# A change to a kernel

A Trainium2 kernel in Tile for eight cores. Each change is traced through the code before it is run; then its result is given, and at the end why.

## The inputs

From the reference program:

~~~python
D_MODEL = 2048
BATCH = 1
SEQ = 256
DEPTH = 2
N_MEM = 256
GRID_W = 64
HEAD_DIM = 128
MIX_WIDTH = D_MODEL
MEM_HEADS = 4
MEM_WIDTH = MEM_HEADS * HEAD_DIM
TOK_WIDTH = MIX_WIDTH - MEM_WIDTH
CHUNK = 128
A_GROUPS = TOK_WIDTH // HEAD_DIM
A_GROUP_DIM = HEAD_DIM
Q_HEADS = TOK_WIDTH // HEAD_DIM
KV_HEADS = 4
Q_PER_KV = Q_HEADS // KV_HEADS
KV_WIDTH = KV_HEADS * HEAD_DIM
Q_BLOCK = 128
ROPE_THETA = 10000.0
ROPE_PAIRS = HEAD_DIM // 4
D_FF = ((8 * D_MODEL // 3 + 255) // 256) * 256
N_MIXERS = 2
N_A = (DEPTH + 1) // 2
N_B = DEPTH // 2
EPS = 1e-6
kernel_name = "hybrid_gmlp_axial_gqa_memory_encoder"
_drawn_inputs = setup_float32
def setup_float32(seed: int = 0) -> dict:
    key = jax.random.key(0)
    ks = jax.random.split(key, 20)
    f32 = jnp.float32
    def nrm(k, shape, fan_in):
        return jax.random.normal(k, shape, f32) * (fan_in ** -0.5)
    def gain(k, shape):
        return 1.0 + 0.02 * jax.random.normal(k, shape, f32)
    return {
        "x": jax.random.normal(ks[0], (BATCH, SEQ, D_MODEL), f32),
        "mem": jax.random.normal(ks[1], (BATCH, N_MEM, D_MODEL), f32),
        "g_mix": gain(ks[2], (DEPTH, D_MODEL)),
        "g_ffn": gain(ks[3], (DEPTH, D_MODEL)),
        "w_in_a": nrm(ks[4], (N_A, D_MODEL, 2 * TOK_WIDTH + MEM_WIDTH), D_MODEL),
        "g_v_a": gain(ks[5], (N_A, TOK_WIDTH)),
        "w_spatial": nrm(ks[6], (N_A, A_GROUPS, CHUNK, CHUNK), CHUNK),
        "b_spatial": 0.02 * jax.random.normal(ks[7], (N_A, A_GROUPS, CHUNK), f32),
        "w_in_b": nrm(ks[8], (N_B, D_MODEL, TOK_WIDTH + 2 * KV_WIDTH + MEM_WIDTH), D_MODEL),
        "g_q_b": gain(ks[9], (N_B, HEAD_DIM)),
        "g_k_b": gain(ks[10], (N_B, HEAD_DIM)),
        "g_mem": gain(ks[11], (DEPTH, D_MODEL)),
        "w_mem_kv": nrm(ks[12], (DEPTH, D_MODEL, 2 * MEM_WIDTH), D_MODEL),
        "g_mq": gain(ks[13], (DEPTH, HEAD_DIM)),
        "g_mk": gain(ks[14], (DEPTH, HEAD_DIM)),
        "w_out": nrm(ks[15], (DEPTH, MIX_WIDTH, D_MODEL), MIX_WIDTH),
        "w_gate_up": nrm(ks[16], (DEPTH, D_MODEL, 2 * D_FF), D_MODEL),
        "w_down": nrm(ks[17], (DEPTH, D_FF, D_MODEL), D_FF),
    }
def setup_float32(seed=0):
    import zlib
    import numpy as np
    out = dict(_drawn_inputs(seed))
    spreads = {}
    factors = {'g_mix': 3.162,
     'g_ffn': 3.025,
     'g_v_a': 4.681,
     'b_spatial': 4.845,
     'g_q_b': 8.0,
     'g_k_b': 8.0,
     'g_mem': 8.0,
     'g_mq': 8.0,
     'g_mk': 8.0}
    for name, (base, spread) in spreads.items():
        noise = np.random.default_rng([zlib.crc32(name.encode()), seed]).standard_normal(out[name].shape)
        drawn = base * np.exp(spread * noise) if base else spread * noise
        out[name] = __import__('jax').numpy.asarray(drawn.astype(out[name].dtype))
    for name, factor in factors.items():
        out[name] = (out[name] * factor).astype(out[name].dtype)
    return out
def setup_inputs():
    return {k: jnp.asarray(v).astype(jnp.bfloat16) for k, v in setup_float32(0).items()}
~~~

## The kernel

This version passes the check below. Parts that the changes do not touch are left out, as marked.

~~~python
import numpy as np
import concourse.bass as bass
from concourse import mybir
from concourse.masks import make_identity
AX = ("core_a", "core_b", "hbm")
GROUPS = [list(range(8))]
BF = mybir.dt.bfloat16
F32 = mybir.dt.float32
H = mybir.dt.float16
AF = mybir.ActivationFunctionType
ALU = mybir.AluOpType
EPS = 1e-6
# ... lines 13 to 38 left out
def kernel(tc, ins, outs):
    nc = tc.nc
    out = outs[0]
    ve, se, te, gp = nc.vector, nc.scalar, nc.tensor, nc.gpsimd
    pid = nc.sync.partition_id()
    j = nc.sync.snap(pid // 2)
    par = nc.sync.snap(pid % 2)
    vpid = nc.vector.partition_id()
    vj = nc.vector.snap(vpid // 2)
    vpar = nc.vector.snap(vpid % 2)
    vp64 = nc.vector.snap(vpar * 64)
    vp128 = nc.vector.snap(vpar * 128)
    vp256 = nc.vector.snap(vpar * 256)
    vq256 = nc.vector.snap(256 - vp256)
    with (
# ... lines 54 to 56 left out
        tc.psum_pool(name="mm", bufs=5) as mmp,
        tc.psum_pool(name="tr", bufs=3) as trp,
        tc.manual_schedule(),
    ):
        def mm(name="mm"):
            return mmp.tile([128, 512], F32, name=name, tag="mm")
        def tr(cols=512, dt=H):
            return trp.tile([128, cols], dt, name="tr", tag="tr")
        paced = []
        held = []
        def hold(ins):
            held.append(ins)
        def wload(out, in_, us=None):
            d = nc.sync.dma_start(out=out, in_=in_)
            if us is None:
                us = 2.0 / 333e3
                for v in out.shape:
                    us *= v
                if 2 * out.shape[-1] < 512:
                    us *= 2
            start = paced[-1][1] if paced else 0.0
            for (_, e, prev) in reversed(paced):
                if e <= start - PACE_US:
                    tc.add_manual_dep(d.ins, prev.ins.name, DEP, reason="pace")
                    break
            while held:
                tc.add_manual_dep(d.ins, held.pop().ins.name, DEP, reason="hold")
            paced.append((start, start + us, d))
            return d
# ... lines 86 to 93 left out
        def warm(func):
            se.activation(out=act_warm[:], in_=act_warm[:], func=func)
        warm(AF.Gelu)
        rows_f = cp.tile([4, 128], BF, name="rows_f")
        nc.scalar.dma_start(out=rows_f[:], in_=ins["g_ffn"].rearrange("l (k p) -> (l k) p", p=128))
        rows_m = cp.tile([4, 128], BF, name="rows_m")
        nc.scalar.dma_start(out=rows_m[:], in_=ins["g_mem"].rearrange("l (k p) -> (l k) p", p=128))
        rows_q = cp.tile([4, 128], BF, name="rows_q")
        nc.scalar.dma_start(out=rows_q[0:2, :], in_=ins["g_mq"][:, :])
        nc.scalar.dma_start(out=rows_q[2:4, :], in_=ins["g_mk"][:, :])
        def kview(w):
            return w.rearrange("(k p) c -> p k c", p=128)
        wa = kview(ins["w_in_a"][0])
        w_in_a = wp.tile([128, 16, 640], BF, name="w_in_a", tag="w_in", bufs=1)
        def load_in_a(k0, k1):
            for (o, n, off) in ((0, 256, pid * 192), (256, 256, pid * 192 + 1536), (512, 128, j * 128 + 3072)):
                d = wload(w_in_a[:, k0:k1, o:o + n], wa[:, k0:k1, bass.ds(off, n)])
# ... lines 111 to 121 stand in the diff
                wload(t[:, i, :], ins["w_mem_kv"][l][128 * i:128 * i + 128, :])
            return t
        w_kv = [load_kv(0), None]
        def load_wout(l):
            t = wp.tile([128, 16, 256], BF, name=f"w_out{l}", tag="w_out", bufs=1)
            v = t[:].rearrange("p (r s) c -> p r s c", s=2)
            w = ins["w_out"][l]
            if l == 0:
                tok = w[0:1536, :].rearrange("(r s) c -> s r c", s=192)
                for r in (0, 4):
                    wload(v[:, r:r + 4, 0, :], tok[0:128, r:r + 4])
                wload(v[0:64, :, 1, :], tok[128:192])
                wload(t[64:128].rearrange("p (r s) c -> p r s c", s=2)[:, :, 1, :], w[1536:2048, :].rearrange("(r p) c -> p r c", p=64))
            else:
                v4 = t[:].rearrange("p (j g) c -> p j g c", g=4)
                tok = w[0:1536, :].rearrange("(j g p) c -> p j g c", g=3, p=128)
                for i in range(4):
                    wload(v4[:, i, 0:3, :], tok[:, i])
                wload(v4[:, :, 3, :], w[1536:2048, :].rearrange("(j p) c -> p j c", p=128))
                return t
            return t
        def load_gu(l, ci, gi, kh, ks=(0, 4)):
            src = kview(ins["w_gate_up"][l])
            o, n = CH[ci]
            t = gu[l].get((ci, kh, gi)) or wp.tile([128, 8, 384], BF, name=f"gu{l}_{ci}{gi}{kh}", tag="gu", bufs=7)
            for k in ks:
                wload(t[:, k:k + 4, 0:n], src[:, 8 * kh + k:8 * kh + k + 4, bass.ds(pid * FL + (gi * FF + o), n)])
            gu[l][ci, kh, gi] = t
        GU = [(ci, gi, kh) for ci in range(2) for gi in range(2) for kh in range(2)]
        def load_wd(l):
            src = ins["w_down"][l].rearrange("(r f) c -> f r c", f=FL)
            ts = []
            for i, (o, n) in enumerate(FT):
                t = wp.tile([128, 8, 256], BF, name=f"wd{l}_{i}", tag="wd", bufs=6)
                for r in (0, 4):
                    wload(t[0:n, r:r + 4, :], src[o:o + n, r:r + 4, :])
# ... lines 158 to 161 left out
        ident_h = cp.tile([128, 128], H, name="ident_h")
        ve.tensor_copy(out=ident_h[:], in_=ident[:])
        ident_f = cp.tile([128, 128], F32, name="ident_f")
        ve.tensor_copy(out=ident_f[:], in_=ident[:])
# ... lines 166 to 171 left out
        eps_t = cp.tile([128, 1], F32, name="eps_t")
        ve.memset(eps_t[:], EPS)
        wk = cp.tile([128, 512], BF, name="wk")
        gp.memset(wk[:], 0.5)
        def keep(n):
            p = mm()
            for _ in range(n):
                te.matmul(p[:], lhsT=ident[:], rhs=wk[:], start=True, stop=True)
        def power(o, s, w):
            gp.tensor_tensor(out=o, in0=s, in1=neghalf[:, 0:w], op=ALU.pow)
        def sum8(o, in_, n):
            jk = ap.tile([128, 8], F32, name="jk8", bufs=2)
            ve.tensor_tensor_reduce(out=jk[:], in0=in_, in1=ones8[:], scale=1.0 / n, scalar=EPS, op0=ALU.mult, op1=ALU.add,
                                    accum_out=o)
        evx0 = ap.tile([128, 2, 8, 129], F32, name="evx0")
        evx = [[evx0[:, h] for h in range(2)], [ap.tile([128, 8, 129], F32, name=f"evx1{h}") for h in range(2)]]
        evm = [ap.tile([128, 8, 128], F32, name=f"evm{h}") for h in range(2)]
        eva = [[ap.tile([128, 8, 384], H, name=f"eva{h}{ci}") for ci in range(2)] for h in range(2)]
        evmix = [e[0][:].rearrange("p r f -> p (r f)")[:, 0:2048].rearrange("p (r f) -> p r f", r=8) for e in eva]
# ... lines 191 to 197 left out
        with tc.collective(replica_groups=GROUPS, shared_outs=shared, sems=29) as cc:
# ... lines 199 to 212 left out
            def xtile(ev, kt):
                R, i = divmod(kt, 2)
# ... lines 215 to 218 left out
            def own_stats(own, h, pay_t):
                junk = ap.tile([128, 256], BF, name="junk", bufs=2)
# ... lines 221 to 235 left out
            for h in range(2):
                for jt in range(2):
                    last = ve.tensor_scalar(out=pays[h][1][:, 128 * jt:128 * jt + 128], in0=xp[h][:, 128 * jt:128 * jt + 128],
# ... lines 239 to 256 left out
            for h in range(2):
                junk = ap.tile([128, 256], BF, name="junk", bufs=2)
                se.activation(out=junk[:], in_=m_own[:, h, :], func=AF.Square, accum_out=mss[:, h:h + 1])
            for i in range(2):
                se.activation(out=mgT[:, 1, i, :], in_=mT[:, 256 * i:256 * i + 256], func=AF.Copy, scale=gM[:, 2 + i:3 + i])
            def mem_kv(l, h, between=None):
                pk = ap.tile([128, 8, 128], F32, name="pk", tag="pd", bufs=2)
                pq = pk[:].bitcast(H).rearrange("p (j q) c -> p j q c", q=2)
                ps = [mm(), mm()]
                for n in range(2):
                    for i in range(2):
                        te.matmul(ps[n][:], lhsT=mgT[:, l, i, 128 * h:128 * h + 128], rhs=w_kv[l][:, i, 512 * n:512 * n + 512],
# ... lines 269 to 277 left out
                se.activation(out=pq[:, :, 1, 0:128], in_=k4, func=AF.Copy)
                if l == 1:
                    v4 = ps[1][:].rearrange("p (j c) -> p j c", j=4)
                    ve.tensor_copy(out=pq[:, :, 0, 128:256], in_=v4)
                    se.activation(out=pq[:, :, 1, 128:256], in_=v4, func=AF.Copy)
# ... lines 283 to 286 left out
                else:
                    se.activation(out=pq[:, :, :, 128:192], in_=v4, func=AF.Copy)
                return pk
            def mem_send(l, h, pk):
                n = 128 if l else 97
                bcast(evm[h][:, :, 0:n], pk[:, :, 0:n], "rearrange")
            for h in range(2):
                mem_send(0, h, mem_kv(0, h))
            for h in range(2):
                se.activation(out=xT[:, :, 128 * h:128 * h + 128], in_=xp[h][:, 0:256].rearrange("p (a b) -> p a b", a=2),
                              func=AF.Copy)
            gcomb = cp.tile([128, 2], F32, name="gcomb")
            p = tr(512, BF)
            te.transpose(p[:, 0:4], rows_q[:], ident[0:4, 0:4])
            te.transpose(p[:, 4:8], rows_f[:], ident[0:4, 0:4])
# ... lines 302 to 304 left out
            ve.tensor_tensor(out=gcomb[:], in0=gqk_m[:, 0:2], in1=gqk_m[:, 2:4], op=ALU.mult)
# ... lines 306 to 309 left out
            g0 = nc.sync.snap(pid * 3 // 2)
            g1 = nc.sync.snap(g0 + par)
            wsp = cp.tile([128, 3, 128], BF, name="wsp")
            gts = ins["w_spatial"][0].rearrange("g t s -> t g s")
            nc.sync.dma_start(out=wsp[:, 0:3:2, :], in_=gts[:, bass.ds(g0, 2), :])
            nc.sync.dma_start(out=wsp[:, 1, :], in_=gts[:, bass.ds(g1, 1), :])
            brow = cp.tile([2, 128], BF, name="brow")
            nc.sync.dma_start(out=brow[:], in_=ins["b_spatial"][0][bass.ds(g0, 2), :])
            rows_v = cp.tile([1, 192], BF, name="rows_v")
            nc.sync.dma_start(out=rows_v[:], in_=ins["g_v_a"][0][bass.ds(pid * 192, 192)].rearrange("(o f) -> o f", o=1))
            ind_d = nc.inline_tensor(np.repeat(np.eye(2, dtype=np.float32), 128, axis=1), name="ind2")
            ind_f = cp.tile([2, 192], F32, name="ind_f")
            nc.sync.dma_start(out=ind_f[:], in_=ind_d[:, bass.ds(par * 64, 192)])
# ... lines 323 to 329 stand in the diff
            gqk = cp.tile([128, 2, 128], BF, name="gqk")
            rtab = cp.tile([128, 3, 2, 2, 128], H, name="rtab")
            gu = [{}, {}]
# ... lines 333 to 340 stand in the diff
                if jt == 0:
                    state["pay"] = payload()
                    state["sq"] = ap.tile([128, 2, 128], BF, name="sq", bufs=2)
                pay_t, pay = state["pay"]
                xs = xT[:, jt, 128 * h:128 * h + 128]
                ve.tensor_tensor(out=xs, in0=xs, in1=src, op=ALU.add)
                se.activation(out=state["sq"][:, jt, :], in_=xs, func=AF.Square)
                last = ve.tensor_scalar(out=pay[:, 128 * jt:128 * jt + 128], in0=xs,
                                        scalar1=gT[:, gcol + jt:gcol + jt + 1], scalar2=None, op0=ALU.mult)
                def fin():
                    p = tr(2, F32)
                    for i in range(2):
                        te.matmul(p[:, 0:1], lhsT=state["sq"][:, i, :], rhs=ones[:], start=(i == 0), stop=(i == 1))
                    c = se.activation(out=pay_t[:, 128:129], in_=p[:, 0:1], func=AF.Copy)
                    bcast(ev, pay_t)
# ... lines 356 to 370 stand in the diff
                for h in range(2):
                    se.activation(out=junk[:, 0:128], in_=p[:, 256 * h:256 * h + 128], func=AF.Square, scale=rmem[h][1][:],
                                  accum_out=ss[:, h:h + 1])
                se.activation(out=ss[:], in_=ss[:], func=AF.Identity, bias=eps_t[:])
                power(ss[:], ss[:], 2)
                for h in range(2):
                    se.activation(out=vm[:, h, :], in_=p[:, 256 * h + 128:256 * h + 2 * nc_], func=AF.Copy, scale=rmem[h][0][:])
                return p, ss, vm
            def mem_keys(l, p, ss):
                kh = ap.tile([128, 2, 128], H, name="kmh", bufs=1)
                for h in range(2):
                    ve.tensor_scalar(out=kh[:, h, :], in0=p[:, 256 * h:256 * h + 128], scalar1=rmem[h][0][:],
                                     scalar2=ss[:, h:h + 1], op0=ALU.mult, op1=ALU.mult)
                return kh
            def mem_keys_t(l, kh):
                kmT = ap.tile([128, 2, 128], H, name="kmT", bufs=2)
                t = tr()
                for h in range(2):
                    te.transpose(t[:, 128 * h:128 * h + 128], kh[:, h, :], ident_h[:])
                ve.tensor_scalar(out=kmT[:].rearrange("p a b -> p (a b)"), in0=t[:, 0:256], scalar1=gcomb[:, l:l + 1],
                                 scalar2=None, op0=ALU.mult)
                return kmT
            def probs(parts, scs, n):
                sm = ap.tile([128, n], F32, name=f"sm{n}", bufs=2)
                nb = ap.tile([128, n], F32, name=f"nb{n}", bufs=2)
                prs = []
                i = 0
                for s, k in parts:
                    ve.tensor_reduce(out=nb[:, i:i + k], in_=s.rearrange("p (a b) -> p a b", a=k),
                                     axis=mybir.AxisListType.X, op=ALU.max)
                    ve.scalar_tensor_tensor(out=nb[:, i:i + k], in0=nb[:, i:i + k], scalar=-1.0, in1=scs[:, i:i + k],
                                            op0=ALU.mult, op1=ALU.mult)
                    for q in range(k):
                        pr = ap.tile([128, 256], H, name="pr", bufs=4)
                        se.activation(out=pr[:], in_=s[:, 256 * q:256 * q + 256], func=AF.Exp, scale=scs[:, i:i + 1],
                                      bias=nb[:, i:i + 1], accum_out=sm[:, i:i + 1])
                        prs.append(pr)
                        i += 1
                return prs, sm
            def norm_diag(sm, i):
                dg = ap.tile([128, 128], H, name="dg", bufs=4)
                ve.tensor_scalar(out=dg[:], in0=ident_h[:], scalar1=sm[:, i:i + 1], scalar2=None, op0=ALU.mult)
                return dg
            def out_proj(l, h, gcol, other=None, oat=12):
                state = {}
                for jt in range(2):
                    p = mm()
                    for kt in range(16):
                        R, i = divmod(kt, 2)
                        if other and (jt, kt) == (0, oat):
                            other()
                        te.matmul(p[:, 0:128], lhsT=w_out[l][:, kt, 128 * jt:128 * jt + 128],
                                  rhs=evmix[h][:, R, 128 * i:128 * i + 128], start=(kt == 0), stop=(kt == 15))
                    last = send_x(h, jt, state, gcol, evx[1][h], p[:, 0:128])
                return last
            def gate_up(l, ci, h, ev, r, between=None):
                n = CH[ci][1]
                ps = [mm(), mm()]
                for gi in range(2):
                    if gi and between:
                        between()
                    for kt in range(16):
                        te.matmul(ps[gi][:, 0:n], lhsT=xtile(ev, kt), rhs=gu[l][ci, kt // 8, gi][:, kt % 8, 0:n],
                                  start=(kt == 0), stop=(kt == 15))
                s = ap.tile([128, 384], H, name="s", tag="pd", bufs=2)
                a = ap.tile([128, 384], H, name="a", bufs=2)
# ... lines 437 to 498 left out
            kmT = mem_keys_t(0, kh)
# ... lines 500 to 502 left out
            for h in range(2):
# ... lines 504 to 506 left out
                junk = ap.tile([128, 256], BF, name="junk", bufs=2)
                se.activation(out=junk[:, 0:192], in_=v[:], func=AF.Square, accum_out=sv[:])
                bcast(evrv[h], sv)
                vg.append(v)
            for h in range(2):
                u = ap.tile([128, 192], H, name="ub", bufs=2)
                se.activation(out=u[:], in_=zp[h][:, 0:192], func=AF.Gelu, scale=rx[h][0][:])
                ub.append(u)
            warm(AF.Exp)
            keep(4)
            t = tr()
            for h in range(2):
                ve.tensor_scalar(out=qb[:, h, :], in0=zq[h][:, 0:128], scalar1=rx[h][1][:], scalar2=None, op0=ALU.mult)
                te.transpose(t[:, 128 * h:128 * h + 128], qb[:, h, :], ident_h[:])
            qT0 = ap.tile([128, 2, 128], H, name="qT0")
            ve.tensor_copy(out=qT0[:].rearrange("p a b -> p (a b)"), in_=t[:, 0:256])
            junk = ap.tile([128, 128], BF, name="junkv", bufs=1)
            for h in range(2):
                ve.tensor_tensor_reduce(out=junk[:], in0=qb[:, h, :], in1=qb[:, h, :], scale=1.0, scalar=EPS,
                                        op0=ALU.mult, op1=ALU.add, accum_out=ssq[:, h:h + 1])
            power(ssq[:], ssq[:], 2)
            s = mm()
            for h in range(2):
                te.matmul(s[:, 256 * h:256 * h + 256], lhsT=qT0[:, h, :], rhs=kmT[:].rearrange("p a b -> p (a b)"),
                          start=True, stop=True)
            tus = []
            for h in range(2):
                t = tr()
                te.transpose(t[:, 0:128], ub[h][:, 0:128], ident_h[:])
                te.transpose(t[0:64, 128:256], ub[h][:, 128:192], ident_h[:])
                tus.append(t)
            pv = mm()
            te.matmul(pv[:, 0:192], lhsT=row1[:], rhs=rows_v[:], start=True, stop=True)
            keep(6)
            scq = ssq
            prs, sm = probs([(s[:], 2)], scq, 2)
            for h in range(2):
                t = ap.tile([128, 192], F32, name="vg", tag="red", bufs=2)
                ve.tensor_tensor(out=t[:], in0=vg[h][:], in1=pv[:, 0:192], op=ALU.mult)
                vg[h] = t
            uT = []
            for h in range(2):
                t = tus[h]
                u = ap.tile([128, 256], H, name="uT", bufs=2)
# ... lines 551 to 553 left out
            mp = [ap.tile([128, 256], H, name="mp", bufs=2) for h in range(2)]
# ... lines 555 to 557 left out
                sum8(rv[:], evrv[h][:, :, 0], 1536)
                power(rv[:], rv[:], 1)
                rvs.append(rv)
            ve.reciprocal(out=sm[:], in_=sm[:])
            keep(3)
            pTp = tr(512, F32)
            for h in range(2):
                dg = norm_diag(sm, h)
                for kc in range(2):
                    te.matmul(pTp[:, 256 * h + 128 * kc:256 * h + 128 * kc + 128], lhsT=prs[h][:, 128 * kc:128 * kc + 128],
                              rhs=dg[:], start=True, stop=True)
            vns = []
            for h in range(2):
                vn = ap.tile([128, 192], H, name="vn", bufs=2)
                ve.tensor_scalar(out=vn[:], in0=vg[h][:], scalar1=rvs[h][:], scalar2=None, op0=ALU.mult)
                vns.append(vn)
            pT = ap.tile([128, 4, 128], H, name="pT2", tag="pT3", bufs=2)
            se.activation(out=pT[:].rearrange("p a b -> p (a b)"), in_=pTp[:], func=AF.Copy)
            for h in range(2):
                p = mm()
                for b in range(3):
                    lo, co = (64, 0) if b == 1 else (0, 64 * b)
                    o = p[lo:lo + 64, co:co + 128]
                    te.matmul(o, lhsT=ind[:, 64 * b:64 * b + 64], rhs=brow[:], start=True, stop=False)
                    te.matmul(o, lhsT=vns[h][:, 64 * b:64 * b + 64], rhs=wspT[:, b, :], start=False, stop=True)
                pm = mm()
                for kc in range(2):
                    te.matmul(pm[64:128, 0:128], lhsT=vm[:, kc, :], rhs=pT[:, 2 * h + kc, :], start=(kc == 0), stop=(kc == 1))
                ve.tensor_tensor(out=mp[h][:, 0:128], in0=p[:, 0:128], in1=uT[h][:, 0:128], op=ALU.mult)
                ve.tensor_tensor(out=mp[h][0:64, 128:256], in0=p[0:64, 128:256], in1=uT[h][0:64, 128:256], op=ALU.mult)
                last = se.activation(out=mp[h][64:128, 128:256], in_=pm[64:128, 0:128], func=AF.Copy)
                bcast(evmix[h], mp[h])
            hold(last)
            load_gu(0, *GU[2])
            load_gu(0, *GU[3], ks=(0,))
            warm(AF.Silu)
            keep(2)
            pk1 = [mem_kv(1, 0)]
            last, fin = out_proj(0, 0, 4)
            hold(last)
            load_gu(0, *GU[3], ks=(4,))
            last, fin = out_proj(0, 1, 4, fin)
            hold(last)
            for g in GU[4:]:
                load_gu(0, *g)
            wd = [load_wd(0), None]
            w_in_b = wp.tile([128, 16, 768], BF, name="w_in_b", tag="w_in", bufs=1)
            load_in_b(w_in_b, 0, 8)
            pk1.append(mem_kv(1, 1, fin))
# ... lines 607 to 625 stand in the diff
            send()
            warm(AF.Exp)
            st = {}
            down_x(0, 0, 1, 0, pa[1])
            down_x(0, 0, 0, 1, pa[0])
            send_x(0, 0, st, 2, evx[0][0], pa[0][:, 0:128])
            down_x(0, 0, 1, 1, pa[1])
            _, fin = send_x(0, 1, st, 2, evx[0][0], pa[1][:, 0:128])
            st = {}
            for jt in range(2):
                p = mm()
                down_x(0, 1, jt, 0, p, fin if jt == 0 else None)
# ... lines 638 to 644 stand in the diff
                p = mm()
                for kt in range(16):
                    if kt in others:
                        others[kt]()
                    te.matmul(p[:, 0:256], lhsT=xtile(evx[0][h], kt), rhs=w_in_b[:, kt, 512:768], start=(kt == 0), stop=(kt == 15))
                return p
            def z_q(q, others={}):
                p = mm()
                for kt in range(16):
                    if kt in others:
                        others[kt]()
                    te.matmul(p[:, 0:256], lhsT=xsel[:, 128 * kt:128 * kt + 128], rhs=w_in_b[:, kt, 256 * q:256 * q + 256],
                              start=(kt == 0), stop=(kt == 15))
                return p
            rx2 = ap.tile([128, 2, 2], F32, name="rx2")
            def stats1(h):
                sum8(rx2[:, h, 0:1], evx0[:, h, :, 128], D)
                power(rx2[:, h, 0:1], rx2[:, h, 0:1], 1)
                ve.tensor_scalar(out=rx2[:, h, 1:2], in0=rx2[:, h, 0:1], scalar1=128.0 ** -0.5, scalar2=None, op0=ALU.mult)
            def rope(h, y, n, out):
                yt = ap.tile([128, 2, 128 * n], H, name=f"yt{n}", bufs=3 - n)
                yr, t2 = yt[:, 0], yt[:, 1]
                ve.tensor_tensor(out=yr, in0=y, in1=rtab[:, h, 0, 0:n, :].rearrange("p a b -> p (a b)"), op=ALU.mult)
                y4 = y.rearrange("p (b s f) -> p b s f", s=2, f=32)
                t4 = t2.rearrange("p (b s f) -> p b s f", s=2, f=32)
                s4 = rtab[:, h, 1, 0:n, :].rearrange("p i (b s f) -> p (i b) s f", s=2, f=32)
                for s_ in range(2):
                    ve.tensor_tensor(out=t4[:, :, s_, :], in0=y4[:, :, 1 - s_, :], in1=s4[:, :, s_, :], op=ALU.mult)
                ve.tensor_tensor(out=out, in0=yr, in1=t2, op=ALU.add)
            def elem_k(h, p):
                r, r2 = rx2[:, h, 0:1], rx2[:, h, 1:2]
                sk = ap.tile([128, 1], F32, name="ssk", bufs=2)
                junk = ap.tile([128, 256], BF, name="junk", bufs=2)
                se.activation(out=junk[:, 0:128], in_=p[:, 0:128], func=AF.Square, scale=r2, accum_out=sk[:])
                se.activation(out=sk[:], in_=sk[:], func=AF.Identity, bias=eps_t[:])
                power(sk[:], sk[:], 1)
                kk = ap.tile([128, 128], H, name="kk", bufs=2)
                rope(h, p[:, 0:128], 1, kk[:])
                se.activation(out=vt[:, h, :], in_=p[:, 128:256], func=AF.Copy, scale=r)
                ve.tensor_scalar(out=kk[:], in0=kk[:], scalar1=r, scalar2=sk[:], op0=ALU.mult, op1=ALU.mult)
                return kk
            def trans_k(h, kk):
                t = tr()
                te.transpose(t[:, 0:128], kk[:], ident_h[:])
                ve.tensor_copy(out=kT[:, h, :], in_=t[:, 0:128])
            def raw_q(p):
                qr = ap.tile([128, 256], H, name="qr", bufs=2)
                se.activation(out=qr[:], in_=p[:, 0:256], func=AF.Copy)
                return qr
            def rope_q(q, qr):
                qk = ap.tile([128, 256], H, name="qk", bufs=2)
# ... lines 696 to 716 stand in the diff
                for i in range(2):
                    keys = kmT1 if (q, i) == (1, 1) else kT
# ... lines 719 to 843 stand in the diff
            keep(2)
            fin()
            r3 = [stats(evx[1][h], f"rx{h}") for h in range(2)]
            xtok = ap.tile([128, 2, 256], F32, name="xtok", tag="yt")
            def mid1():
                for h in range(2):
                    p = tr(256, F32)
                    for jt in range(2):
                        te.transpose(p[:, 128 * jt:128 * jt + 128], xT[:, jt, 128 * h:128 * h + 128], ident_f[:])
                    ve.tensor_copy(out=xtok[:, h, :], in_=p[:])
            def finish(h, p, c0, c1):
                n = (c1 - c0) // 2
                fo = ap.tile([128, n], F32, name=f"fo{n}", tag="mp", bufs=2)
                ve.tensor_tensor(out=fo[:].bitcast(BF), in0=p[:, 0:c1 - c0], in1=xtok[:, h, c0:c1], op=ALU.add)
# ... lines 858 to 862 left out
            p = mm()
# ... lines 864 to 867 left out
            ps = [mm(), mm()]
            for ci in range(2):
                for jt in range(2):
                    down_tok(1, 1, 128 * jt, 128 * jt + 128, ci, ps[jt])
                    if ci == 1:
                        finish(1, ps[jt], 128 * jt, 128 * jt + 128)
            store(1)
~~~

## The check

Each version is built for the chip and then run in the instruction-level simulator with its race detector on. The run must end, and the outputs must be finite and agree with the reference within bounds. A version can fail by a data race, a semaphore race, a deadlock, NaN or inf, wrong values, a read of memory that it has not written, or a refusal by the build. The simulator fills memory that was never written with NaN and refuses most reads of bytes that still belong to an earlier tile. Tile gives a tile its slot at its first write; tiles of one tag take their slots in the order in which the code first writes them, while other ready work may be reordered; a deadlock over slots is found when the kernel is built. The race detector takes semaphore waits and drains, with what follows from them, as order. Queue order serves between TensorE's matmuls and transposes, except in the row-tile case below; on another engine it does not order a compute instruction's write after an earlier compute instruction's read, whatever the distance. It also counts as data races, when nothing orders them, two engines on one PSUM bank and 32-partition quadrant, reads included; two matmuls from different row tiles of one tiling mode into one bank and quadrant; and two Pool instructions in which different Q7 cores both read or both write the same 16 partitions, the cores being counted from each operand's start partition. A wait on an engine's compute instruction covers its earlier compute instructions. Most reads of SBUF or PSUM bytes last written under another tensor's name are refused, padding included.

## Change 1, to the kernel above

~~~diff
--- before.py
+++ after.py
@@ -111,11 +111,11 @@
             return d
         def load_in_b(t, n0, n1):
             wb = kview(ins["w_in_b"][0])
-            kv = ((512, 128, j * 128 + 1536), (640, 128, j * 128 + 2048))
-            qs = ((0, 384, j * 384), (384, 128, j * 128 + 2560))
-            pieces = [(p, k0) for part in (kv, qs) for k0 in range(0, 16, 4) for p in part]
-            for (o, n, off), k0 in pieces[n0:n1]:
-                wload(t[:, k0:k0 + 4, o:o + n], wb[:, k0:k0 + 4, bass.ds(off, n)])
+            qs, mq, kk, vv = ((0, 384, j * 384), (384, 128, j * 128 + 2560), (512, 128, j * 128 + 1536), (640, 128, j * 128 + 2048))
+            pieces = [(p, k) for k in range(4) for p in (kk, vv)]
+            pieces += [(qs, 0), (mq, 0), (mq, 1), (qs, 1), (qs, 2), (qs, 3), (mq, 2), (mq, 3)]
+            for (o, n, off), k in pieces[n0:n1]:
+                wload(t[:, 4 * k:4 * k + 4, o:o + n], wb[:, 4 * k:4 * k + 4, bass.ds(off, n)])
         def load_kv(l):
             t = wp.tile([128, 2, 1024], BF, name=f"w_kv{l}", tag="w_kv", bufs=1)
             for i in range(2):
@@ -323,7 +323,7 @@
             w_out = [load_wout(0), None]
             w_kv[1] = load_kv(1)
             rope_d = nc.inline_tensor(rope_tables(), name="rope_tab")
-            rt = ap.tile([128, 3, 2, 2, 32], F32, name="rt", tag="yt")
+            rt = ap.tile([128, 2, 2, 2, 32], F32, name="rt", tag="yt")
             rows_b = cp.tile([1, 2, 128], BF, name="rows_b")
             nc.sync.dma_start(out=rows_b[:, 0, :], in_=ins["g_q_b"][:, :])
             nc.sync.dma_start(out=rows_b[:, 1, :], in_=ins["g_k_b"][:, :])
@@ -333,8 +333,7 @@
             for g in GU[:2]:
                 load_gu(0, *g)
             rv_ = rt[:].rearrange("p h a b f -> p h a (b f)")
-            wload(rv_[:, 0:2], rope_d[:, :, :].rearrange("(h p) a d -> p h a d", p=128), 0.4)
-            wload(rv_[:, 2], rope_d[bass.ds(par * 128, 128), :, :], 0.2)
+            wload(rv_, rope_d[:, :, :].rearrange("(h p) a d -> p h a d", p=128), 0.4)
             row1 = cp.tile([1, 128], BF, name="row1")
             ve.memset(row1[:], 1.0)
             def send_x(h, jt, state, gcol, ev, src):
@@ -356,15 +355,19 @@
                     return c
                 return last, fin
             rmem = []
-            def mem_take(l):
+            def mem_sum(l, h, p):
+                nc_ = 128 if l else 96
+                for R in range(8):
+                    te.matmul(p[:, 256 * h:256 * h + 2 * nc_], lhsT=ident_h[:], rhs=evm[h][:, R, 0:nc_].bitcast(H),
+                              start=(R == 0), stop=(R == 7))
+            def mem_take(l, p=None):
                 if not rmem:
                     rmem.extend(stats(evm[h], f"rmem{h}", 96) for h in range(2))
-                p = mm()
                 nc_ = 128 if l else 96
-                for h in range(2):
-                    for R in range(8):
-                        te.matmul(p[:, 256 * h:256 * h + 2 * nc_], lhsT=ident_h[:], rhs=evm[h][:, R, 0:nc_].bitcast(H),
-                                  start=(R == 0), stop=(R == 7))
+                if p is None:
+                    p = mm()
+                    for h in range(2):
+                        mem_sum(l, h, p)
                 ss = ap.tile([128, 2], F32, name="kms", bufs=1)
                 vm = ap.tile([128, 2, 2 * nc_ - 128], H, name=f"vm{l}")
                 junk = ap.tile([128, 256], BF, name="junk", bufs=2)
@@ -607,19 +610,23 @@
             r1 = [stats(evx[1][h], f"rx{h}") for h in range(2)]
             for h in range(2):
                 mem_send(1, h, pk1[h])
+            half = bass.ds(vpar, 1)
             def mid0():
                 p = mm()
                 te.matmul(p[:, 0:256], lhsT=row1[:], rhs=rows_b[:].rearrange("o a d -> o (a d)"), start=True, stop=True)
                 ve.tensor_copy(out=gqk[:].rearrange("p a d -> p (a d)"), in_=p[:, 0:256])
+                rto = ap.tile([128, 1, 2, 2, 32], F32, name="rto")
+                ve.tensor_copy(out=rto[:], in_=rt[:, half])
                 for h, i in ((0, 0), (1, 0), (2, 0), (2, 1)):
+                    rs = rto[:, 0] if h == 2 else rt[:, h]
                     g4 = gqk[:, 0 if h == 2 else 1, :].rearrange("p (b s f) -> p b s f", b=2, s=2)
                     c4 = rtab[:, h, 0, i, :].rearrange("p (b s f) -> p b s f", b=2, s=2)
                     s4 = rtab[:, h, 1, i, :].rearrange("p (b s f) -> p b s f", b=2, s=2)
                     for s_ in range(2):
-                        ve.tensor_tensor(out=c4[:, :, s_, :], in0=rt[:, h, 0], in1=g4[:, :, s_, :], op=ALU.mult)
-                    ve.scalar_tensor_tensor(out=s4[:, :, 0, :], in0=rt[:, h, 1], scalar=-1.0, in1=g4[:, :, 1, :],
+                        ve.tensor_tensor(out=c4[:, :, s_, :], in0=rs[:, 0], in1=g4[:, :, s_, :], op=ALU.mult)
+                    ve.scalar_tensor_tensor(out=s4[:, :, 0, :], in0=rs[:, 1], scalar=-1.0, in1=g4[:, :, 1, :],
                                             op0=ALU.mult, op1=ALU.mult)
-                    ve.tensor_tensor(out=s4[:, :, 1, :], in0=rt[:, h, 1], in1=g4[:, :, 0, :], op=ALU.mult)
+                    ve.tensor_tensor(out=s4[:, :, 1, :], in0=rs[:, 1], in1=g4[:, :, 0, :], op=ALU.mult)
             send = ffn_up(0, evx[1], r1, mid0)
             pa = [mm(), mm()]
             down_x(0, 0, 0, 0, pa[0])
@@ -638,7 +645,7 @@
                 down_x(0, 1, jt, 1, p)
                 last, finB = send_x(1, jt, st, 2, evx[0][1], p[:, 0:128])
                 hold(last)
-                load_in_b(w_in_b, 8 + 2 * jt, 10 + 6 * jt)
+                load_in_b(w_in_b, 8 + 3 * jt, 11 + 5 * jt)
             kT = ap.tile([128, 2, 128], H, name="kT")
             vt = ap.tile([128, 2, 128], H, name="vt")
             def z_kv(h, others={}):
@@ -696,21 +703,30 @@
                 n = 2 - q
                 rope(2, qr[:, 0:128 * n], n, qk[:, 0:128 * n])
                 return [qk[:, 0:128], (qk, qr)[q][:, 128:256]]
-            def squares(qr):
+            def squares(qr, dve):
                 ss = ap.tile([128, 2], F32, name="ssq2", bufs=2)
                 junk = ap.tile([128, 256], BF, name="junk", bufs=2)
                 for c in range(2):
                     sl = qr[:, 128 * c:128 * c + 128]
-                    ve.tensor_tensor_reduce(out=junk[:, 0:128], in0=sl, in1=sl, scale=rr[:], scalar=EPS, op0=ALU.mult,
-                                            op1=ALU.add, accum_out=ss[:, c:c + 1])
+                    if dve:
+                        ve.tensor_tensor_reduce(out=junk[:, 0:128], in0=sl, in1=sl, scale=rr[:], scalar=EPS, op0=ALU.mult,
+                                                op1=ALU.add, accum_out=ss[:, c:c + 1])
+                    else:
+                        se.activation(out=junk[:, 0:128], in_=sl, func=AF.Square, scale=rsel[:, 0, 1:2], accum_out=ss[:, c:c + 1])
+                if not dve:
+                    se.activation(out=ss[:], in_=ss[:], func=AF.Identity, bias=eps_t[:])
                 power(ss[:], ss[:], 2)
                 return ss
-            def trans_q(qk):
+            def trans_q(qk, dve):
                 t = tr()
                 for i in range(2):
                     te.transpose(t[:, 128 * i:128 * i + 128], qk[i], ident_h[:])
                 qT = ap.tile([128, 2, 128], H, name="qT", bufs=2)
-                se.activation(out=qT[:].rearrange("p a b -> p (a b)"), in_=t[:, 0:256], func=AF.Copy)
+                o = qT[:].rearrange("p a b -> p (a b)")
+                if dve:
+                    ve.tensor_copy(out=o, in_=t[:, 0:256])
+                else:
+                    se.activation(out=o, in_=t[:, 0:256], func=AF.Copy)
                 return qT
             def scores(q, qT):
                 s = mm()
@@ -719,125 +735,131 @@
                     te.matmul(s[:, 256 * i:256 * i + 256], lhsT=qT[:, i, :], rhs=keys[:].rearrange("p a b -> p (a b)"),
                               start=True, stop=True)
                 return s
-            def maxes(s, ss):
+            def softmax(s, ss):
+                sc = ap.tile([128, 2], F32, name="sc2", bufs=2)
                 nb = ap.tile([128, 2], F32, name="nb2b", bufs=2)
-                ve.tensor_reduce(out=nb[:], in_=s[:].rearrange("p (a b) -> p a b", a=2), axis=mybir.AxisListType.X, op=ALU.max)
-                sc = ap.tile([128, 2], F32, name="sc2", bufs=2)
-                ve.tensor_scalar(out=sc[:], in0=ss[:], scalar1=rsel[:, 0, 1:2], scalar2=None, op0=ALU.mult)
-                ve.scalar_tensor_tensor(out=nb[:], in0=nb[:], scalar=-1.0, in1=sc[:], op0=ALU.mult, op1=ALU.mult)
-                return sc, nb
-            def exps(s, sc, nb):
                 sm = ap.tile([128, 2], F32, name="sm2b", bufs=2)
                 prs = []
+                for i in range(2):
+                    ve.tensor_reduce(out=nb[:, i:i + 1], in_=s[:, 256 * i:256 * i + 256], axis=mybir.AxisListType.X, op=ALU.max)
+                    if i == 0:
+                        ve.tensor_scalar(out=sc[:], in0=ss[:], scalar1=rsel[:, 0, 1:2], scalar2=None, op0=ALU.mult)
+                    ve.scalar_tensor_tensor(out=nb[:, i:i + 1], in0=nb[:, i:i + 1], scalar=-1.0, in1=sc[:, i:i + 1],
+                                            op0=ALU.mult, op1=ALU.mult)
                 for i in range(2):
                     pr = ap.tile([128, 256], H, name="pr", bufs=4)
                     se.activation(out=pr[:], in_=s[:, 256 * i:256 * i + 256], func=AF.Exp, scale=sc[:, i:i + 1],
                                   bias=nb[:, i:i + 1], accum_out=sm[:, i:i + 1])
                     prs.append(pr)
                 return prs, sm
-            def norm_t(prs, sm):
-                ve.reciprocal(out=sm[:], in_=sm[:])
-                pa = tr(512, F32)
-                for i in range(2):
-                    dg = norm_diag(sm, i)
-                    for kc in range(2):
-                        o = 256 * kc + 128 * i
-                        te.matmul(pa[:, o:o + 128], lhsT=prs[i][:, 128 * kc:128 * kc + 128], rhs=dg[:], start=True, stop=True)
+            def norm_t(prs, sm, i):
+                ve.reciprocal(out=sm[:, i:i + 1], in_=sm[:, i:i + 1])
+                dg = norm_diag(sm, i)
+                pa = tr(256, F32)
+                for kc in range(2):
+                    te.matmul(pa[:, 128 * kc:128 * kc + 128], lhsT=prs[i][:, 128 * kc:128 * kc + 128], rhs=dg[:],
+                              start=True, stop=True)
                 return pa
-            def values(q, pT):
-                p = mm()
-                for a, b, v in ((0, 256, vt),) if q == 0 else ((0, 128, vt), (128, 256, vm1)):
-                    for kc in range(2):
-                        te.matmul(p[:, a:b], lhsT=v[:, kc, :], rhs=pT[:, 256 * kc + a:256 * kc + b], start=(kc == 0), stop=(kc == 1))
-                return p
+            def copy_t(pa, dve):
+                pT = ap.tile([128, 256], H, name="pT4", tag="pT3", bufs=4)
+                if dve:
+                    ve.tensor_copy(out=pT[:], in_=pa[:])
+                else:
+                    se.activation(out=pT[:], in_=pa[:], func=AF.Copy)
+                return pT
+            def values(p, i, v, pT):
+                for kc in range(2):
+                    te.matmul(p[:, 128 * i:128 * i + 128], lhsT=v[:, kc, :], rhs=pT[:, 128 * kc:128 * kc + 128],
+                              start=(kc == 0), stop=(kc == 1))
             stats1(0)
             pk0 = z_kv(0, {4: finB})
+            pm1 = mm()
+            mem_sum(1, 0, pm1)
             w_out[1] = load_wout(1)
-            for g in GU[:2]:
-                load_gu(1, *g)
+            load_gu(1, *GU[0])
+            load_gu(1, *GU[1], ks=(0,))
             k0 = elem_k(0, pk0)
             sum8(rx2[:, 1, 0:1], evx0[:, 1, :, 128], D)
             power(rx2[:, 1, 0:1], rx2[:, 1, 0:1], 1)
-            rsel = ap.tile([128, 1, 2], F32, name="rsel")
-            half = bass.ds(vpar, 1)
             ve.tensor_copy(out=xsel.bitcast(F32).rearrange("p (o r f) -> p o r f", o=1, r=8), in_=evx0[:, half, :, 0:128])
             ve.tensor_scalar(out=rx2[:, 1, 1:2], in0=rx2[:, 1, 0:1], scalar1=128.0 ** -0.5, scalar2=None, op0=ALU.mult)
-            kp1, ks1, vm1 = mem_take(1)
-            trans_k(0, k0)
-            kh1 = mem_keys(1, kp1, ks1)
+            def mid_k0():
+                trans_k(0, k0)
+            pk1 = z_kv(1, {12: mid_k0})
+            mem_sum(1, 1, pm1)
+            k1 = elem_k(1, pk1)
+            rsel = ap.tile([128, 1, 2], F32, name="rsel")
             ve.tensor_copy(out=rsel[:], in_=rx2[:, half, :])
             rr = ap.tile([128, 1], F32, name="rr")
             ve.tensor_tensor(out=rr[:], in0=rsel[:, 0, 1:2], in1=rsel[:, 0, 1:2], op=ALU.mult)
-            pk1 = z_kv(1)
-            k1 = elem_k(1, pk1)
+            kp1, ks1, vm1 = mem_take(1, pm1)
+            kh1 = mem_keys(1, kp1, ks1)
             late = {}
             def mid_k():
+                trans_k(1, k1)
+            def mid_m():
                 late["kmT"] = mem_keys_t(1, kh1)
-                trans_k(1, k1)
-            pq0 = z_q(0, {14: mid_k})
-            kmT1 = late["kmT"]
+            pq0 = z_q(0, {6: mid_k})
             qr0 = raw_q(pq0)
             qk0 = rope_q(0, qr0)
-            ss0 = squares(qr0)
+            ss0 = squares(qr0, False)
             def mid_q():
-                late["qT"] = trans_q(qk0)
+                late["qT"] = trans_q(qk0, False)
             def mid_s():
                 late["s"] = scores(0, late["qT"])
-            pq1 = z_q(1, {8: mid_q, 14: mid_s})
+            pq1 = z_q(1, {2: mid_m, 8: mid_q, 13: mid_s})
+            kmT1 = late["kmT"]
             s0 = late["s"]
-            sc0, nb0 = maxes(s0, ss0)
+            e0 = softmax(s0, ss0)
             qr1 = raw_q(pq1)
-            prs0 = exps(s0, sc0, nb0)
+            ss1 = squares(qr1, True)
             qk1 = rope_q(1, qr1)
-            ss1 = squares(qr1)
-            qT1 = trans_q(qk1)
-            pa0 = norm_t(*prs0)
+            qT1 = trans_q(qk1, True)
+            pa0 = [norm_t(*e0, i) for i in range(2)]
             s1 = scores(1, qT1)
-            pT0 = ap.tile([128, 512], H, name="pT3", bufs=2)
-            se.activation(out=pT0[:], in_=pa0[:], func=AF.Copy)
-            sc1, nb1 = maxes(s1, ss1)
+            pT0 = [copy_t(pa0[i], False) for i in range(2)]
+            e1 = softmax(s1, ss1)
+            p0 = mm()
+            for i in range(2):
+                values(p0, i, vt, pT0[i])
             keep(2)
-            p0 = values(0, pT0)
-            prs1 = exps(s1, sc1, nb1)
             mp0 = ap.tile([128, 256], H, name="mp", bufs=2)
             last = ve.tensor_copy(out=mp0[:], in_=p0[:, 0:256])
             bcast(evmix[0], mp0)
-            hold(last)
-            load_gu(1, *GU[2])
-            warm(AF.Silu)
-            keep(2)
-            pa1 = norm_t(*prs1)
-            pT1 = ap.tile([128, 512], H, name="pT3", bufs=2)
-            ve.tensor_copy(out=pT1[:, 0:256], in_=pa1[:, 0:256])
-            se.activation(out=pT1[:, 256:512], in_=pa1[:, 256:512], func=AF.Copy)
-            p1 = values(1, pT1)
+            p1 = mm()
+            for i in range(2):
+                pa = norm_t(*e1, i)
+                pT = copy_t(pa, i == 0)
+                values(p1, i, (vt, vm1)[i], pT)
             mp1 = ap.tile([128, 256], H, name="mp", bufs=2)
             last = se.activation(out=mp1[:], in_=p1[:, 0:256], func=AF.Copy)
             bcast(evmix[1], mp1)
+            warm(AF.Silu)
             hold(last)
-            load_gu(1, *GU[3])
+            load_gu(1, *GU[1], ks=(4,))
             wo = w_out[1][:].rearrange("p (j g) c -> p j g c", g=4)
             po = [[mm() for jt in range(2)] for h in range(2)]
+            def proj(q, h, jt):
+                for n in range(8):
+                    j4, e = divmod(n, 2)
+                    te.matmul(po[h][jt][:, 0:128], lhsT=wo[:, j4, 2 * q + e, 128 * jt:128 * jt + 128],
+                              rhs=evmix[q][:, 2 * j4 + h, 128 * e:128 * e + 128], start=(q == 0 and n == 0), stop=(q == 1 and n == 7))
             for h in range(2):
                 for jt in range(2):
-                    for n in range(8):
-                        j4, e = divmod(n, 2)
-                        te.matmul(po[h][jt][:, 0:128], lhsT=wo[:, j4, e, 128 * jt:128 * jt + 128],
-                                  rhs=evmix[0][:, 2 * j4 + h, 128 * e:128 * e + 128], start=(n == 0), stop=False)
+                    proj(0, h, jt)
+            keep(4)
             fin = None
             for h in range(2):
                 st = {}
                 for jt in range(2):
-                    if h and jt:
+                    proj(1, h, jt)
+                    if h and not jt:
                         fin()
-                    for n in range(8):
-                        j4, e = divmod(n, 2)
-                        te.matmul(po[h][jt][:, 0:128], lhsT=wo[:, j4, 2 + e, 128 * jt:128 * jt + 128],
-                                  rhs=evmix[1][:, 2 * j4 + h, 128 * e:128 * e + 128], start=False, stop=(n == 7))
                     last, fin_ = send_x(h, jt, st, 6, evx[1][h], po[h][jt][:, 0:128])
-                    if jt:
-                        fin = fin_
+                fin = fin_
             hold(last)
+            load_gu(1, *GU[2])
+            load_gu(1, *GU[3])
             for g in GU[4:]:
                 load_gu(1, *g)
             wd[1] = load_wd(1)
~~~

### Trace

1. Hunks, in order.
 - `load_in_b`: new 16-piece order into `w_in_b` (tag `w_in`).
 - `rt`: `[128,3,2,2,32]` becomes `[128,2,2,2,32]`, tag `yt`; its two loads become one.
 - `mem_take`: the sums move into `mem_sum(l, h, p)`, with an optional PSUM tile.
 - `mid0`: `half` is defined earlier; new `rto`; `rs` selects the source.
 - The `load_in_b` slice bounds change.
 - `squares`, `trans_q`: an engine flag.
 - `maxes`/`exps` become `softmax`; `norm_t`, `copy_t` and `values` go per head. Tag `pT3` is used with `bufs=4`; `tr` tiles shrink to 256 columns.
 - The layer-1 mixer is reordered: `pm1`, `mid_k0`, `mid_m`, the `gu` loads and holds, `proj`, `keep(4)`, and the place of `fin`.

2. `load_in_b` coverage. The list holds 8 kv pieces (k=0..3, kk then vv), then 8 others: qs 0,1,2,3 and mq 0,1,2,3, each once. Calls: `(0, 8)`; for jt=0 `8 + 0, 11 + 0`; for jt=1 `11, 16`. Pieces 0..15 are each loaded once. Row tiles are `4 * k`, at most 12:16, and columns are 0:384, 384:512, 512:640, 640:768. Every byte that `z_kv` (512:768) and `z_q` (0:256, 256:512) read is written first.

3. `rt`. `rope_d` has 256 rows; `(h p) a d -> p h a d` gives `[128,2,2,64]`, matching `rv_`. The removed third block held rows `par * 128`, which is block h=par. `rt[:, half]` with `half = bass.ds(vpar, 1)` picks that block, and `vpar` is a VectorE value used by `ve.tensor_copy`. `rto` is `[128,1,2,2,32]`, the shape of the source slice: four free dimensions, one of size 1, which the 4-D operand layout holds. `rto[:, 0]` and `rt[:, h]` are both `[128,2,2,32]`, so `rs[:, 0]` is `[128,2,32]` and matches `g4[:, :, s_, :]`. The `yt` slot is still sized by `xtok` at 2048 bytes. `xtok` is first written in `mid1`, after the last read of `rt` in `mid0`.

4. `mem_sum` in PSUM. For l=1, `2 * nc_` is 256, so h=0 fills columns 0:256 and h=1 fills 256:512 of one bank. Does the `start` of h=1 destroy h=0? By the Trainium skill's PSUM page, the first matmul clears has_written bits over the whole bank, not data. The h=0 group stopped at R=7 before h=1 starts, so its sums stay. `mem_take(1, pm1)` follows both sums. `rmem` was filled by the l=0 call, whose `p is None` branch does the old work. `evm` is sent by `mem_send(1, h, ...)` well before the first `mem_sum(1, 0, pm1)`.

5. Slots of `mm` (5). First writes: pk0, pm1, pk1, pq0, pq1, then s0 from `mid_s` at kt=13. The sixth needs a freed slot, and `elem_k(0, pk0)` reads pk0 without depending on pq1. Next s1 needs another slot freed: pk1's readers are in `elem_k(1, pk1)` and pm1's in `mem_take` and `mem_keys`, none waiting for s1. Then p0, the tile of `keep(2)`, and p1 follow; pk1, pq0 and pq1 have been consumed by `elem_k` and `raw_q`. Four `po` tiles follow, then `keep(4)` as a fifth. The `po` tiles take slots of pq1, s1, p0 and the keep tile, and keep(4) takes p1's, which `mp1` frees without needing `po`. No cycle.

6. Slots of `tr` (3). k0, k1, the kmT transpose, qT0, qT1, pa0[0], pa0[1], then one per head of e1. Each has an SBUF copy issued before the fourth successor is written. `pa0` holds two and qT1's tile is copied before `scores(1, qT1)`, so all fit.

7. Two engines on one bank in `softmax`: may ACT's `Exp` of head 0 meet VectorE's reduce of head 1 in the `s` bank? Both reductions stand before both exps in the code, and Tile orders same-bank pairs of two engines within a tensor, so the exps follow the second reduce. `copy_t` reads a separate tile per head, so ACT and VectorE copies of e1 are in different banks.

8. `squares`. With `dve` False, ACT sums `(x * rsel)^2`, then Identity adds `eps_t`; the old form gives `rr * x^2` summed from EPS, with `rr = rsel^2`. They agree. `rsel` and `rr` are written before the first call, and `rx2[:, 1, :]` is complete before `rsel` copies it.

9. Names and closures. `kmT1` is assigned after `z_q(1, ...)`, while `mid_s` evaluates it only for (1,1), so `scores(0)` never touches it. `mid_k` at kt=6 of `z_q(0)` writes the second half of `kT` before `mid_s` reads it. `pk1` as a list is last used in `mem_send`, then rebound.

10. `norm_t` and `values`. `pa[:, 128 * kc]` holds keys by queries for head i; `values` accumulates kc=0,1 into `p[:, 128 * i]`. Head 1's start clears bits after head 0's group stopped. `(vt, vm1)[i]` matches the old split. `e1` and `e0` have two `sm2b` slots, and four `pr` slots suffice.

11. Tag `pT3`: layer 0 asks `bufs=2` with 1024-byte tiles, layer 1 `bufs=4` with 512-byte tiles. With two slots, pT0[0], pT0[1] fill them and `values(p0, ...)` frees them before e1's copies; with four it is looser, at 2 KiB more. Neither can hang. Whether the builder objects to differing counts is not shown, and the left-out lines prevent a space total; `rto` adds 512 bytes.

12. `gu` and holds. `load_gu(1, *GU[1], ks=(0,))` stores the tile under its key and the later `ks=(4,)` finds it, so both halves land before `ffn_up`. The held loads wait on `mp1` and the last `send_x`; those need `w_out[1]`, which is queued earlier, and no later load.

13. `proj` and `fin`. Each `po` bank starts at q=0,n=0 and stops at q=1,n=7. `keep(4)` writes another bank. `fin` of h=0 runs after `proj(1, 1, 0)`; its closure holds the h=0 dictionary. After the loop `fin` is h=1's jt=1 closure, called by the later `fin()`. Both broadcasts occur once.

14. Weighing: no printed line gives a fault. The riskiest new access is the shared `pm1` bank filled in two separated groups, closed by `stop=(R == 7)` of h=0 before h=1 and by the reads coming only from `mem_take(1, pm1)` on. What remains open is the mixed `bufs` on `pT3` and the unseen space total. The forecast is a pass.

Verdict before the run: it passes the check (chance of passing: 77 in 100).

### Result

The version was refused by the build.

~~~text
AssertionError: In a pool, same tags must have the same bufs, align_bytes and offset, but bufs 4 != 2 or align_bytes 32 != 32 or offset None != None for pT3
~~~

## Trying a fix

Step 11 sets out both requests for `pT3` and leaves the builder's view open. The message settles it: bufs 4 is the line in `copy_t`, bufs 2 is layer 0's `pT2`. One count is needed; two slots suffice by that step and add no space.

~~~diff
--- before.py
+++ after.py
@@ -762,5 +762,5 @@
                 return pa
             def copy_t(pa, dve):
-                pT = ap.tile([128, 256], H, name="pT4", tag="pT3", bufs=4)
+                pT = ap.tile([128, 256], H, name="pT4", tag="pT3", bufs=2)
                 if dve:
                     ve.tensor_copy(out=pT[:], in_=pa[:])
~~~

Both printed requests for `pT3` now give 2, so the assertion holds and the tag keeps its old 2 KiB. For its slot the third copy waits only for `values(p0, 0, ...)` and the fourth for `values(p0, 1, ...)`, both earlier on TensorE, so no cycle arises. The other printed tags agree in their counts. What weighs against is a fault the refusal hid: the 512 bytes of `rto`, its sliced copy, or the new order of the PSUM tiles. Chance of passing: 84 in 100.

The patched version passed the check.

The run confirms that equal counts under `pT3` satisfy the build, that two slots deadlock nowhere, and that no hidden fault shows in the simulator; the patched version was not run on a chip. The patch cures the fault. It gives up the four slots: each copy of `e1` waits for `values` to finish with an earlier tile. The other place is `bufs=4` on `pT2`, 2048 bytes more than two slots, which no run tested.

## Why change 1 failed

A tag names one set of slots in its pool, so each request under it must give the same `bufs`, `align_bytes` and `offset`; the build's message states this rule, and here only `bufs` differs. Both requests come from `ap`, and differing shapes and names are not what it objects to. Before the change the layer-1 tiles asked for as many slots as layer 0's, and that equality protected the shared tag.

On a chip. The build refuses this version, so no program exists and nothing reaches a chip.

The trace in hindsight. Step 11 reached the very lines, but it tested them only for a hang ("Neither can hang") and for space, and left the builder's rule with "Whether the builder objects to differing counts is not shown". Its reasoning "with two slots ... with four it is looser" assumed that either count could serve a single tag. Step 14 then listed the matter as open, yet ranked `pm1` as the riskiest access and forecast a pass. The half of step 11 about two slots holds: the patched version has them and passed.

Step 6 is also loose. With three `tr` slots, a slot must be free when a tile's third successor is first written, not only by its fourth. Its list omits the tile that `finB` writes through `p = tr(2, F32)`, called in `z_kv(0, {4: finB})`. Step 12 says that `mp1` and the last `send_x` need `w_out[1]`; only `send_x` does, through `proj`, while `mp1` is copied from `p1`, which `values` fills without it. None of these slips bears on the result.

The space figures in step 11 recount correctly: four slots of 1024 bytes instead of two add 2048 bytes, and `rto` is 512 bytes. The patched version adds only the latter.

To carry over. When a change puts a tile on an existing pool tag with a new `bufs`, compare that count with every other allocation under the tag in the same pool, unchanged layers included, and do the same for `align_bytes` and `offset`. The builder refuses two different counts, even where either one alone would avoid a slot deadlock.
